# A change to a kernel

A Trainium2 kernel in Tile for eight cores. Each change is traced through the code before it is run; then its result is given, and at the end why.

## The inputs

From the reference program:

~~~python
D_MODEL = 1024
BATCH = 1
SEQ = 128
DEPTH = 4
DEC_BATCH = 1
DEC_SEQ = 512
PAST_LEN = 128
GRID_W = 64
N_MIXERS = 3
N_HEADS = 16
N_KV_HEADS = 4
HEAD_DIM = D_MODEL // N_HEADS
Q_PER_KV = N_HEADS // N_KV_HEADS
QKV_DIM = (N_HEADS + 2 * N_KV_HEADS) * HEAD_DIM
WINDOW = 128
BLOCK = 128
ROPE_THETA = 10000.0
POOL_WINDOWS = (2, 4, 8, 16)
N_POOL_GROUPS = 4
POOL_GROUP_DIM = D_MODEL // N_POOL_GROUPS
N_FFT_GROUPS = 4
FFT_GROUP_DIM = D_MODEL // N_FFT_GROUPS
D_FF = ((8 * D_MODEL // 3 + 127) // 128) * 128
CONV_W = 3
EPS = 1e-6
NEG_INF = -1e30
N_ATTN_LAYERS = (DEPTH + 2) // 3
N_POOL_LAYERS = (DEPTH + 1) // 3
N_FFT_LAYERS = DEPTH // 3
kernel_name = 'hybrid_diffusion_prefix_trunk_step'
_drawn_inputs = setup_float32
def setup_float32(seed: int = 0) -> dict:
    key = jax.random.key(0)
    ks = jax.random.split(key, 24)
    def nrm(k, shape, scale=1.0):
        return jax.random.normal(k, shape, jnp.float32) * scale
    cache_shape = (DEC_BATCH, N_ATTN_LAYERS, PAST_LEN, N_KV_HEADS, HEAD_DIM)
    return {
        'x_prompt': nrm(ks[0], (BATCH, SEQ, D_MODEL)),
        'x_sample': nrm(ks[1], (DEC_BATCH, DEC_SEQ, D_MODEL)),
        'cache_k': nrm(ks[2], cache_shape),
        'cache_v': nrm(ks[3], cache_shape),
        'c': nrm(ks[4], (DEC_BATCH, D_MODEL)),
        'c_ctx': nrm(ks[5], (D_MODEL,)),
        'norm_mix': 1.0 + nrm(ks[6], (DEPTH, D_MODEL), 0.1),
        'norm_ffn': 1.0 + nrm(ks[7], (DEPTH, D_MODEL), 0.1),
        'ada_w': nrm(ks[8], (DEPTH, D_MODEL, 6 * D_MODEL), 0.5 * D_MODEL ** -0.5),
        'ada_b': nrm(ks[9], (DEPTH, 6 * D_MODEL), 0.02),
        'attn_w_qkv': nrm(ks[10], (N_ATTN_LAYERS, D_MODEL, QKV_DIM), D_MODEL ** -0.5),
        'attn_q_norm': 1.0 + nrm(ks[11], (N_ATTN_LAYERS, HEAD_DIM), 0.1),
        'attn_k_norm': 1.0 + nrm(ks[12], (N_ATTN_LAYERS, HEAD_DIM), 0.1),
        'attn_sink': nrm(ks[13], (N_ATTN_LAYERS, N_HEADS)),
        'attn_w_o': nrm(ks[14], (N_ATTN_LAYERS, N_HEADS * HEAD_DIM, D_MODEL), (N_HEADS * HEAD_DIM) ** -0.5),
        'pool_w': nrm(ks[15], (N_POOL_LAYERS, N_POOL_GROUPS, POOL_GROUP_DIM, POOL_GROUP_DIM), POOL_GROUP_DIM ** -0.5),
        'pool_scale': 1.0 + nrm(ks[16], (N_POOL_LAYERS, D_MODEL), 0.1),
        'fnet_w': nrm(ks[17], (N_FFT_LAYERS, D_MODEL, D_MODEL), D_MODEL ** -0.5),
        'ffn_w_in': nrm(ks[18], (DEPTH, D_MODEL, 2 * D_FF), D_MODEL ** -0.5),
        'ffn_conv_w': nrm(ks[19], (DEPTH, CONV_W, 2 * D_FF), CONV_W ** -0.5),
        'ffn_conv_b': nrm(ks[20], (DEPTH, 2 * D_FF), 0.02),
        'ffn_w_out': nrm(ks[21], (DEPTH, D_FF, D_MODEL), D_FF ** -0.5),
    }
def setup_float32(seed=0):
    import zlib
    import numpy as np
    out = dict(_drawn_inputs(seed))
    spreads = {}
    factors = {'cache_k': 3.174, 'attn_q_norm': 8.0, 'attn_sink': 8.0, 'ffn_conv_b': 5.079}
    for name, (base, spread) in spreads.items():
        noise = np.random.default_rng([zlib.crc32(name.encode()), seed]).standard_normal(out[name].shape)
        drawn = base * np.exp(spread * noise) if base else spread * noise
        out[name] = __import__('jax').numpy.asarray(drawn.astype(out[name].dtype))
    for name, factor in factors.items():
        out[name] = (out[name] * factor).astype(out[name].dtype)
    return out
def setup_inputs():
    return {k: jnp.asarray(v).astype(jnp.bfloat16) for k, v in setup_float32(0).items()}
~~~

## The kernel

This version passes the check below. Parts that the changes do not touch are left out, as marked.

~~~python
import math
import numpy as np
import ml_dtypes
from concourse import mybir, bass
M8 = ("core_a", "core_b", "hbm")
ALU = mybir.AluOpType
ACT = mybir.ActivationFunctionType
AX = mybir.AxisListType
BF = mybir.dt.bfloat16
F32 = mybir.dt.float32
I32 = mybir.dt.int32
EPS = 1e-6
P = 128
CH = [(256, 0), (256, 0), (128, 1)]
# ... lines 15 to 80 left out
def kernel(tc, ins, outs):
    nc = tc.nc
    V, S, G, T, SP = nc.vector, nc.scalar, nc.gpsimd, nc.tensor, nc.sync
# ... lines 84 to 89 left out
    with st:
# ... lines 91 to 93 left out
        kp = st.enter_context(tc.sbuf_pool(name="work", bufs=2))
        sp = st.enter_context(tc.sbuf_pool(name="small", bufs=2))
# ... lines 96 to 103 left out
        ident = cp.tile([P, P], BF, name="ident")
        rows = cp.tile([64, P], BF, name="rows")
        scr = cp.tile([P, 8], F32, name="scr")
        V.memset(scr[:, bass.ds(pidv, 1)], 0.0)
        S.dma_start(out=rows[0:8, :], in_=ins["c"].rearrange("b (k p) -> (b k) p", p=P))
        S.dma_start(out=rows[8:16, :], in_=ins["c_ctx"].rearrange("(k p) -> k p", p=P))
        S.dma_start(out=ident[:], in_=tabs["ident"][:, :])
        S.dma_start(out=rows[16:40, :], in_=ins["ada_b"].rearrange("l (t p) -> (l t) p", p=P))
        S.dma_start(out=rows[40:44, :], in_=ins["norm_mix"][:, :])
        S.dma_start(out=rows[44:48, :], in_=ins["norm_ffn"][:, :])
        G.dma_start(out=rows[48:49, :], in_=ins["pool_scale"][:, :])
        adaw = {}
        def load_ada(l, mark=None):
            t = wp.tile([P, 8, 768], BF, name="adaw", tag="adaw", bufs=1)
            src = ins["ada_w"][l].rearrange("(k p) c -> p k c", p=P)
            w = 4 if l else 2
            for h in range(0, 8, w):
                load(t[:, h:h + w], src[:, h:h + w], mark)
            adaw[l] = t
        load_ada(0)
        xin = cp.tile([P, 5, P], BF, name="xin")
        G.dma_start(out=xin[:, 0:4, :], in_=ins["x_sample"][0].rearrange("(t p) c -> p t c", p=P))
        G.dma_start(out=xin[:, 4, :], in_=ins["x_prompt"][0])
# ... lines 127 to 202 left out
        NT = [n // P for n, _ in CH]
# ... lines 204 to 219 left out
        pt = ps([P, 64], BF, "tp", 1)
# ... lines 221 to 224 left out
        S.activation(out=csil[:].rearrange("p k c -> p c k"), in_=cols[:, 0:16].rearrange("p (c k) -> p c k", c=2), func=ACT.Silu)
# ... lines 226 to 228 left out
        def ada(l):
            ms = sp.tile([P, 6, 2], F32, name="ms", tag="ms")
            for h in range(2):
                pa = ps([P, 6, 2], F32, "mm", 3)
                for t in range(6):
                    for k in range(4):
                        T.matmul(pa[:, t, :], lhsT=adaw[l][:, 4 * h + k, t * P:(t + 1) * P], rhs=csil[:, 4 * h + k, :], start=(k == 0), stop=(k == 3))
                trig["ms", l] = V.tensor_tensor(out=ms[:], in0=pa[:], in1=(ms[:] if h else adab[:, l, :].unsqueeze(2).broadcast_to([P, 6, 2])), op=ALU.add)
            trig[l] = bcast(Mb[:, l], ms[:].rearrange("p t c -> p (t c)"), repeat="R p f -> S p R f")
            yield
        def ada_own(l):
            mv = Mb[:, l].rearrange("p r (t c) -> p (r t) c", c=2).rearrange("p (m j) c -> p m j c", m=6)
            o = cp.tile([P, 6, 2], F32, name=f"own{l}")
            V.tensor_copy(o[:].unsqueeze(2), mv[:, :, bass.ds(pidv, 1), :])
            gs = cp.tile([P, 2, 2], F32, name=f"gs{l}")
            for w in range(2):
                V.scalar_tensor_tensor(out=gs[:, w, :], in0=o[:, 3 * w + 1, :], scalar=1.0, in1=cols[:, 40 + 4 * w + l:41 + 4 * w + l].broadcast_to([P, 2]), op0=ALU.add, op1=ALU.mult)
            sh = cp.tile([P, 2, 8, 2], BF, name=f"sh{l}")
            own[l] = (o, gs, sh)
        def ada_shift(l):
            mv = Mb[:, l].rearrange("p r (t c) -> p (r t) c", c=2).rearrange("p (m j) c -> p m j c", m=6)
            V.tensor_copy(own[l][2][:], mv[:, 0::3, :, :])
        for _ in ada(0):
            pass
        xc = [cp.tile([P, n], F32, name=f"x{c}") for c, (n, _) in enumerate(CH)]
        load_rope(trig["ms", 0])
        sq0 = []
        pq0 = ps([P, 8], F32, "sc", 4)
        for c in range(3):
            for i in range(NT[c]):
                t = 2 * c + i
                pt = ps([P, P], BF, "mm", 3)
                T.transpose(pt[:], xin[:, t, :], ident[:])
                (V.tensor_copy if i == 0 else S.copy)(xc[c][:, i * P:(i + 1) * P], pt[:])
            sq = kp.tile([P, CH[c][0]], BF, name=f"sq{c}", tag=f"sq{c}")
            S.activation(out=sq[:], in_=xc[c][:], func=ACT.Square)
            sq0.append(sq)
        for c in range(3):
            for i in range(NT[c]):
# ... lines 268 to 271 left out
        def prep_rope(j):
            g3 = gq8[:, j, :].rearrange("p (h d) -> p h d", h=3)
            V.tensor_copy(g3[:, 0:2, :], gqk[:, j, 0, :].unsqueeze(1).broadcast_to([P, 2, 64]))
            V.tensor_scalar(out=g3[:, 2, :], in0=gqk[:, j, 1, :], scalar1=8.0, scalar2=None, op0=ALU.mult)
            g4 = gq8[:, j, :].rearrange("p (g s e) -> p g s e", s=2, e=16)
            gw = sp.tile([P, 192], BF, name="gw", tag="gw")
            w4 = gw[:].rearrange("p (g s e) -> p g s e", s=2, e=16)
            for s_ in range(2):
                V.tensor_copy(w4[:, :, s_, :], g4[:, :, 1 - s_, :])
            V.tensor_tensor(out=cg[:, j], in0=rope[:, 0].rearrange("p (t f) -> p t f", t=4), in1=gq8[:, j, :].unsqueeze(1).broadcast_to([P, 4, 192]), op=ALU.mult)
            V.tensor_tensor(out=sg_[:, j], in0=rope[:, 1].rearrange("p (t f) -> p t f", t=4), in1=gw[:].unsqueeze(1).broadcast_to([P, 4, 192]), op=ALU.mult)
# ... lines 283 to 285 left out
        def prep_attn():
            V.tensor_copy(sinks[:].unsqueeze(2), sink[:].rearrange("p j (k t) -> p j k t", t=2)[:, :, bass.ds(pidv, 1), :])
            V.tensor_scalar(out=nsink[:], in0=sinks[:], scalar1=-1.0, scalar2=None, op0=ALU.mult)
            for j in range(2):
                G.tensor_copy(ckin[:, j, 1, :], ckin[:, j, 0, :])
                pt = ps([P, P], BF, "tp", 1)
                T.transpose(pt[:], ckin[:, j].rearrange("p a d -> p (a d)"), ident[:])
# ... lines 293 to 295 left out
        def prep_conv():
            pt = ps([P, 3, 32], BF, "tp", 1)
            for t in range(3):
                T.transpose(pt[:, t, :], cw[:, t * P:(t + 1) * P], ident[0:32, 0:32])
# ... lines 300 to 302 left out
        def prep_ffn(l):
            sh = own[l][2]
            pw_ = ps([P, 6, 2], F32, "tp", 1)
            for mt in range(3):
                for h in range(2):
                    for k in range(8):
                        T.matmul(pw_[:, 2 * mt + h, :], lhsT=win[l][:, k, h, mt * P:(mt + 1) * P], rhs=sh[:, 1, k, :], start=(k == 0), stop=(k == 7))
            pad = kp.tile([P, 6, 2], BF, name="pad", tag="pad")
            V.tensor_scalar(out=pad[:], in0=pw_[:], scalar1=-1.0, scalar2=None, op0=ALU.mult)
            cb = kp.tile([P, 6, 2], F32, name="cb", tag="cb")
            cvv = convs[:].rearrange("p t (h l) -> p t h l", h=2)[:, :, :, l].unsqueeze(3).broadcast_to([P, 3, 2, 2])
            cbb = convc[:, :, 24:32].rearrange("p t (h l) -> p t h l", h=2)[:, :, :, l].unsqueeze(3).broadcast_to([P, 3, 2, 2])
            c4 = cb[:].rearrange("p (t h) c -> p t h c", h=2)
            V.tensor_tensor(out=c4, in0=pw_[:].rearrange("p (t h) c -> p t h c", h=2), in1=cvv, op=ALU.mult)
            V.tensor_tensor(out=c4, in0=c4, in1=cbb, op=ALU.add)
            ffc[l] = (pad, cb)
# ... lines 319 to 325 stand in the diff
                    V.tensor_scalar(out=dgs[l][:, 2 * mt + h, i, :], in0=ident[:], scalar1=convc[:, mt, q:q + 1], scalar2=None, op0=ALU.mult)
        bias = {}
        def prep_bias(l, j, conds=(0, 1)):
            sh = own[l][2]
            for cd in conds:
                pb = ps([P, 256], F32, "sc", 4)
                for k in range(8):
                    T.matmul(pb[:], lhsT=sh[:, 0, k, cd:cd + 1].broadcast_to([P, P]), rhs=wqkv[j][:, k, :], start=(k == 0), stop=(k == 7))
                b = kp.tile([P, 256], F32, name="qb", tag=f"rb{cd}", bufs=1)
                V.tensor_copy(b[:], pb[:])
                bias[j, cd] = b
                yield
        Wcs = cp.tile([P, 8, 256], BF, name="Wcs")
        def prep_fft():
            fv = fw[:].rearrange("p (g j) c -> p g j c", j=2)
            wv = Wcs[:].rearrange("p (g t) c -> p g t c", t=2)
            for ct in range(2):
                for s_ in range(2):
                    pf = ps([P, 4, P], F32, "sc", 4)
                    for jt in range(2):
                        T.matmul(pf[:], lhsT=dftD[:, jt, s_, ct * P:(ct + 1) * P], rhs=fv[:, :, jt, :], start=(jt == 0), stop=(jt == 1))
                    V.tensor_copy(wv[:, :, ct, s_ * P:(s_ + 1) * P], pf[:])
                    yield
        fsv = cp.tile([P, 2], F32, name="fsv")
        def prep_fsv(l):
            pv = ps([P, 2], F32, "tp", 1)
            for k in range(8):
                T.matmul(pv[:], lhsT=Wcs[:, k, 0:P], rhs=own[l][2][:, 0, k, :], start=(k == 0), stop=(k == 7))
            yield
            for cd, L in ((0, 512), (1, 128)):
                V.tensor_scalar(out=fsv[:, cd:cd + 1], in0=pv[:, cd:cd + 1], scalar1=math.sqrt(L / 256), scalar2=None, op0=ALU.mult)
        bg = []
        def fill(n):
            while n > 0 and bg:
                try:
                    next(bg[0])
                    n -= 1
                except StopIteration:
                    bg.pop(0)
        def drain():
            while bg:
                fill(1)
        mhalf = cp.tile([P, 8], F32, name="mhalf")
        V.memset(mhalf[:], -0.5)
        def rsqrt(out, v, w):
            G.tensor_tensor(out=out, in0=v, in1=mhalf[:, 0:w], op=ALU.pow)
# ... lines 372 to 374 left out
        def send_a(l, w, c):
            n, cd = CH[c]
            hf = kp.tile([P, WID[c] // 2], F32, name=f"hs{c}", tag=f"hs{c}")
            sq = kp.tile([P, n], BF, name=f"sq{c}", tag=f"sq{c}")
            S.activation(out=sq[:], in_=xc[c][:], func=ACT.Square)
            V.tensor_scalar(out=hf[:].bitcast(BF)[:, 0:n], in0=xc[c][:], scalar1=own[l][1][:, w, cd:cd + 1], scalar2=None, op0=ALU.mult)
            pend[c] = (hf, sq)
        def send_b(c):
            n, cd = CH[c]
            hf, sq = pend[c]
            g = gen[c]
            gen[c] ^= 1
            pq = ps([P, 2], F32, "tp", 1)
            for i in range(NT[c]):
                T.matmul(pq[:, i:i + 1], lhsT=sq[:, i * P:(i + 1) * P], rhs=ones[:], start=True, stop=True)
            V.tensor_scalar(out=hf[:, n // 2:], in0=pq[:, 0:NT[c]], scalar1=EPS / 8, scalar2=None, op0=ALU.add)
            cur[c] = Hb[g][c]
            return bcast(Hb[g][c][:], hf[:], repeat="R p f -> S p R f")
        def recv(c):
            n = CH[c][0]
            Hf = cur[c]
            v = sp.tile([P, NT[c]], F32, name="ssv", tag=f"ssv{c}")
            V.tensor_reduce(out=v[:], in_=Hf[:, :, n // 2:].rearrange("p r t -> p t r"), axis=AX.X, op=ALU.add)
            r = sp.tile([P, NT[c]], F32, name="rr", tag=f"rr{c}")
            rsqrt(r[:], v[:], NT[c])
            return Hf[:].bitcast(BF), r
        def add_x(c, psum, gain):
            V.scalar_tensor_tensor(out=xc[c][:], in0=psum, scalar=gain, in1=xc[c][:], op0=ALU.mult, op1=ALU.add)
        qkT, vt, ys = {}, {}, {}
        def qkv_mm(j, c, H):
            pq = ps([P, NT[c], 256], F32, "mm", 3)
            for i in range(NT[c]):
                for k in range(8):
                    T.matmul(pq[:, i, :], lhsT=H[:, k, i * P:(i + 1) * P], rhs=wqkv[j][:, k, :], start=(k == 0), stop=(k == 7))
            return pq
        class Post:
            def __init__(self, j, c, pqs, r):
                self.j, self.c, self.pqs, self.r = j, c, pqs, r
                self.nt = NT[c]
            def rotate(self):
                j, c, nt = self.j, self.c, self.nt
                cd = CH[c][1]
                self.qf = qf = kp.tile([P, nt, 256], BF, name="qf", tag=f"qf{nt}", bufs=2)
                for i in range(nt):
                    V.scalar_tensor_tensor(out=qf[:, i, :], in0=self.pqs[:, i, :], scalar=self.r[:, i:i + 1], in1=bias[j, cd][:], op0=ALU.mult, op1=ALU.add)
                self.sq = kp.tile([P, nt, 192], F32, name="qsq", tag=("zs0" if c == 0 else "zs1" if c == 1 else "zs2"), bufs=1)
                S.activation(out=self.sq[:], in_=qf[:, :, 0:192], func=ACT.Square)
                self.t1 = t1 = kp.tile([P, nt, 192], BF, name="rt1", tag="rt1", bufs=2)
                if cd == 1:
                    V.tensor_tensor(out=t1[:, 0, :], in0=qf[:, 0, 0:192], in1=gq8[:, j, :], op=ALU.mult)
                else:
                    t2 = kp.tile([P, nt, 192], BF, name="rt2", tag="rt2", bufs=2)
                    V.tensor_tensor(out=t1[:], in0=qf[:, :, 0:192], in1=cg[:, j, 2 * c:2 * c + nt, :], op=ALU.mult)
                    for i in range(nt):
                        for s_ in range(2):
                            q4 = qf[:, i, 0:192].rearrange("p (g s e) -> p g s e", s=2, e=16)
                            o4 = t2[:, i].rearrange("p (g s e) -> p g s e", s=2, e=16)
                            sn = sg_[:, j, 2 * c + i, :].rearrange("p (g s e) -> p g s e", s=2, e=16)
                            V.tensor_tensor(out=o4[:, :, s_, :], in0=q4[:, :, 1 - s_, :], in1=sn[:, :, s_, :], op=ALU.mult)
                    V.tensor_tensor(out=t1[:], in0=t1[:], in1=t2[:], op=ALU.add)
            def norms(self):
                nt = self.nt
                v = sp.tile([P, nt * 3], F32, name="qv", tag=f"qv{nt}")
# ... lines 438 to 452 stand in the diff
                    G.tensor_copy(self.kvs[:, 64:128], qf[:, 0, 192:256])
# ... lines 454 to 459 stand in the diff
                T.transpose(pt[:, 0:128], qk[:, i, 0:128], ident[:])
                T.transpose(pt[:, 128:256], qk[:, i, 128:256], ident[:])
                t = kp.tile([P, 256], BF, name="qkT", tag=f"qkT{2 * c + i}", bufs=1)
                (V.tensor_copy if i == 0 else S.copy)(t[:], pt[:])
                qkT[2 * c + i] = t
        def at_keys(j, t):
# ... lines 466 to 474 left out
        os_t = {}
        def at_mm(j, t):
# ... lines 477 to 479 left out
            for h in range(2):
                hs = slice(64 * h, 64 * h + 64)
                sc = ps([P, nk * P], F32, "sc", 4)
                for a, (kt, _, mk) in enumerate(keys):
                    T.matmul(sc[:, a * P:(a + 1) * P], lhsT=qkT[t][hs, 0:128], rhs=kt[hs, :], start=True, stop=(mk is None))
                    if mk is not None:
                        T.matmul(sc[:, a * P:(a + 1) * P], lhsT=ident[:], rhs=masks[:, mk, :], start=False, stop=True)
                scs.append(sc)
            att[t] = dict(keys=keys, scs=scs)
        def at_max(j, t):
            d = att[t]
            nk = len(d["keys"])
            mx = sp.tile([P, 2], F32, name="mx", tag="mx")
            nm = sp.tile([P, 2], F32, name="nm", tag="nm", bufs=3)
            d["es"] = es = sp.tile([P, 2], F32, name="es", tag="es", bufs=3)
            d["den"] = den = sp.tile([P, 2], F32, name="den", tag="den", bufs=3)
            d["prs"] = []
            for h in range(2):
                V.tensor_reduce(out=mx[:, h:h + 1], in_=d["scs"][h][:], axis=AX.X, op=ALU.max)
                V.scalar_tensor_tensor(out=nm[:, h:h + 1], in0=mx[:, h:h + 1], scalar=ys[t][1][:, h:h + 1], in1=nsink[:, j, h:h + 1], op0=ALU.mult, op1=ALU.min)
                pr = kp.tile([P, 512], BF, name="pr", tag="pr", bufs=4)
                S.activation(out=pr[:, 0:nk * P], in_=d["scs"][h][:], func=ACT.Exp, bias=nm[:, h:h + 1], scale=ys[t][0][:, h:h + 1], accum_out=den[:, h:h + 1])
                d["prs"].append(pr)
            V.tensor_tensor(out=es[:], in0=sinks[:, j, :], in1=nm[:], op=ALU.add)
        def at_exp(t):
            S.activation(out=att[t]["es"][:], in_=att[t]["es"][:], func=ACT.Exp)
        def at_pt(t):
            d = att[t]
            nk = len(d["keys"])
            d["pT"] = []
            for h in range(2):
                pt = ps([P, 512], BF, "mm", 3)
                for a in range(nk):
                    T.transpose(pt[:, a * P:(a + 1) * P], d["prs"][h][:, a * P:(a + 1) * P], ident[:])
                pT = kp.tile([P, 512], BF, name="pT", tag="pT", bufs=3)
                (V.tensor_copy if h == 0 else S.copy)(pT[:, 0:nk * P], pt[:, 0:nk * P])
                d["pT"].append(pT)
        def at_pv(t):
# ... lines 518 to 520 left out
            po = ps([P, P], F32, "mm", 3)
            for h in range(2):
                for a, (_, vv, _m) in enumerate(d["keys"]):
                    T.matmul(po[:, 64 * h:64 * h + 64], lhsT=d["pT"][h][:, a * P:(a + 1) * P], rhs=vv, start=(a == 0), stop=(a == nk - 1))
            V.tensor_tensor(out=den[:], in0=den[:], in1=es[:], op=ALU.add)
            V.reciprocal(den[:], den[:])
            on = kp.tile([P, P], BF, name="on", tag="on")
            V.tensor_tensor(out=on[:].rearrange("p (h d) -> p h d", h=2), in0=po[:].rearrange("p (h d) -> p h d", h=2), in1=den[:].unsqueeze(2).broadcast_to([P, 2, 64]), op=ALU.mult)
            d["on"] = on
# ... lines 530 to 536 stand in the diff
            if i == NT[c] - 1:
                bcast(Ob[c][:], os_t[c][:], repeat="R p f -> S p R f")
        def wo_mm(j, c):
            pm_ = ps([P, CH[c][0]], F32, "mm", 3)
# ... lines 541 to 627 stand in the diff
            at_mm(j, 4)
            at_max(j, 4)
            at_exp(4)
            yield
            at_pt(4)
            yield
# ... lines 634 to 639 stand in the diff
            pm_ = wo_mm(j, 2)
            add_x(2, pm_[:], own[l][0][:, 2, 1:2])
            send_a(l, 1, 2)
            for i_out, off in ((2, 0), (3, 64)):
                SP.dma_start(out=outs[i_out][0, j], in_=KV[j][:].rearrange("p (g b) f -> p g b f", b=2)[:, :, 0, off:off + 64])
            yield
            send_b(2)
            yield
        def tok_mm(H, i, W, w, r, t, eng):
# ... lines 649 to 655 stand in the diff
                V.tensor_scalar(out=y[:, 0:w], in0=py[:], scalar1=r[:, i:i + 1], scalar2=None, op0=ALU.mult)
            return y
        MS = (("mm", 3), ("sc", 4))
        gp = cp.tile([P, 2], F32, name="gp")
        def pool_mm(c, ys):
            po = ps([P, CH[c][0]], F32, "mm", 3)
            if c == 2:
                T.matmul(po[:], lhsT=ys[4][:, 0:P], rhs=pm[:, 2048:2176], start=True, stop=True)
            else:
                tin = (0, 1, 2) if c == 0 else (1, 2, 3)
                for a, t in enumerate(tin):
                    T.matmul(po[:], lhsT=ys[t][:, 0:P], rhs=pm[:, 512 * t + 256 * c:512 * t + 256 * c + 256], start=(a == 0), stop=(a == 2))
            return po
        def fft_mm(c, ys):
            po = ps([P, CH[c][0]], F32, "mm", 3)
            if c == 2:
                for s_ in range(2):
                    T.matmul(po[:], lhsT=ys[4][:, s_ * P:(s_ + 1) * P], rhs=dftL[:, 4096 + 128 * s_:4224 + 128 * s_], start=(s_ == 0), stop=(s_ == 1))
            else:
                for t in range(4):
                    for s_ in range(2):
                        off = (t * 2 + s_) * 512 + 256 * c
                        T.matmul(po[:], lhsT=ys[t][:, s_ * P:(s_ + 1) * P], rhs=dftL[:, off:off + 256], start=(t == 0 and s_ == 0), stop=(t == 3 and s_ == 1))
            return po
        def fft_shift(l, c):
            cd = CH[c][1]
            if c != 1:
                V.scalar_tensor_tensor(out=xc[c][:, 0:1], in0=fsv[:, cd:cd + 1], scalar=own[l][0][:, 2, cd:cd + 1], in1=xc[c][:, 0:1], op0=ALU.mult, op1=ALU.add)
        MIX = {1: (pool_mm, Wp, 128), 2: (fft_mm, Wcs, 256)}
        def mix_s(l):
            mm, W, w = MIX[l]
            if l == 1:
                V.tensor_scalar(out=gp[:], in0=own[l][0][:, 2, :], scalar1=cols[:, 48:49], scalar2=None, op0=ALU.mult)
# ... lines 689 to 704 stand in the diff
                fft_shift(l, 2)
            gain = gp[:, 1:2] if l == 1 else own[l][0][:, 2, 1:2]
            H, r = recv(2)
            ys = {4: tok_mm(H, 0, W, w, r, 4, 0)}
            yield
            po = mm(2, ys)
            add_x(2, po[:], gain)
            send_a(l, 1, 2)
            yield
            sent[0] = send_b(2)
            yield
        sent = [None]
        us = [cp.tile([P, 6, 514], BF, name="us0"), cp.tile([P, 6, 130], BF, name="us1")]
# ... lines 718 to 734 stand in the diff
                self.n, self.cd = CH[c]
# ... lines 736 to 743 stand in the diff
                H = cur[self.c][:].bitcast(BF)
                pu = ps([P, self.n], F32, *MS[m % 2])
                for k in range(8):
                    i = T.matmul(pu[:], lhsT=win[self.l][:, k, m % 2, (m // 2) * P:(m // 2 + 1) * P], rhs=H[:, k, 0:self.n], start=(k == 0), stop=(k == 7))
                if m < 1:
                    self.late.append((m, pu))
                elif m == 1:
                    pr = ps([P, self.n], F32, "mm", 3)
                    for e in range(2):
                        T.matmul(pr[:], lhsT=onesb[:], rhs=self.D[:, e].rearrange("p t q -> p (t q)"), start=(e == 0), stop=(e == 1))
                    S.copy(self.rb[:], pr[:])
# ... lines 755 to 760 left out
        def conv(l, c, mt):
            n, cd = CH[c]
            base = 1 + (256 if c == 1 else 0)
            pad, cb = ffc[l]
            dg = dgs[l]
            pc = ps([P, 2, n], F32, "sc", 4)
            for h in range(2):
                m = 2 * mt + h
                for i in range(3):
                    T.matmul(pc[:, h, :], lhsT=dg[:, m, i, :], rhs=us[cd][:, m, base - 1 + i:base - 1 + i + n], start=(i == 0), stop=(i == 2))
            sg = kp.tile([P, 256], BF, name="sg", tag="sg", bufs=2)
            S.activation(out=sg[:, 0:n], in_=pc[:, 0, :], func=ACT.Silu, bias=cb[:, 2 * mt, cd:cd + 1])
            V.scalar_tensor_tensor(out=acts[c][:, mt, :], in0=pc[:, 1, :], scalar=cb[:, 2 * mt + 1, cd:cd + 1], in1=sg[:, 0:n], op0=ALU.add, op1=ALU.mult)
        zs_t = {}
        def down(l, c, mo):
            n, cd = CH[c]
            if mo == 0:
                zs_t[c] = kp.tile([P, 8, n], BF, name="zs", tag=f"zs{c}", bufs=1)
            pd = ps([P, n], F32, *MS[mo % 2])
            for kk in range(3):
                kpn = P if kk < 2 else 96
                T.matmul(pd[:], lhsT=wout[l][0:kpn, kk, mo * P:(mo + 1) * P], rhs=acts[c][0:kpn, kk, :], start=(kk == 0), stop=(kk == 2))
            (S.copy if mo % 2 else V.tensor_copy)(zs_t[c][:, mo, :], pd[:])
            if mo == 7:
                bcast(Zb[c][:], zs_t[c][:], rearrange="R p S f -> S p R f")
        def zsum(l, c):
            n, cd = CH[c]
            pz = ps([P, n], F32, "mm", 3)
            for k in range(8):
                T.matmul(pz[:], lhsT=ident[:], rhs=Zb[c][:, k, :], start=(k == 0), stop=(k == 7))
# ... lines 791 to 815 stand in the diff
                if m == 3:
                    conv(l, 0, 0)
                elif m == 5:
                    conv(l, 0, 1)
            conv(l, 0, 2)
            fill(1)
            conv(l, 1, 0)
            fill(1)
            conv(l, 1, 1)
            fill(1)
            for mo in range(4):
                down(l, 0, mo)
            fill(1)
            conv(l, 1, 2)
# ... lines 830 to 864 stand in the diff
            for mt in range(3):
                conv(l, 2, mt)
                yield
            for mo in range(0, 8, 2):
                down(l, 2, mo)
                down(l, 2, mo + 1)
                yield
        def z_p(l):
            zsum(l, 2)
            send_a(l + 1, 0, 2)
            yield
            send_b(2)
            yield
        def store(c):
            cd = CH[c][1]
            for i in range(NT[c]):
                t = 2 * c + i
                pt = ps([P, P], F32, "mm", 3)
                T.transpose(pt[:], xc[c][:, i * P:(i + 1) * P], identf[:])
                ft = kp.tile([P, P], BF, name="ft", tag="ft")
                (V.tensor_copy if i == 0 else S.copy)(ft[:], pt[:])
                F = Ob[c][:].rearrange("p a b -> p (a b)")[:, i * 1024:(i + 1) * 1024]
                bcast(F.rearrange("p (r f) -> p r f", r=8), ft[:], repeat="R p f -> S p R f")
                dst = outs[1][0, t * P:(t + 1) * P, :] if cd == 0 else outs[0][0]
                SP.dma_start(out=dst, in_=F)
        def nop(n):
            for i in range(n):
                yield
        ada_own(0)
        for c, (n, cd) in enumerate(CH):
            hf = kp.tile([P, WID[c] // 2], F32, name=f"hs{c}", tag=f"hs{c}")
            V.tensor_scalar(out=hf[:].bitcast(BF)[:, 0:n], in0=xc[c][:], scalar1=own[0][1][:, 0, cd:cd + 1], scalar2=None, op0=ALU.mult)
            V.tensor_scalar(out=hf[:, n // 2:], in0=pq0[:, 2 * c:2 * c + NT[c]], scalar1=EPS / 8, scalar2=None, op0=ALU.add)
            gen[c] ^= 1
            cur[c] = Hb[0][c]
            mk = bcast(Hb[0][c][:], hf[:], repeat="R p f -> S p R f")
            if c == 0:
                first = mk
        ada_shift(0)
        for _ in prep_bias(0, 0, (0,)):
            pass
        load_small(first)
        prep_rope(0)
        load_wo(0, mk)
        load_conv(mk)
        load_ffn(0, mk)
        load_ada(1, mk)
# ... lines 912 to 918 stand in the diff
            prep_rope(1)
            yield
        def hk0(m):
            load_ffn(1, m)
        def ld0():
            load_ada(2, sent[0])
            yield
# ... lines 926 to 939 stand in the diff
        def late2():
# ... lines 941 to 953 stand in the diff
~~~

## The check

Each version is built for the chip and then run in the instruction-level simulator with its race detector on. The run must end, and the outputs must be finite and agree with the reference within bounds. A version can fail by a data race, a semaphore race, a deadlock, NaN or inf, wrong values, a read of memory that it has not written, or a refusal by the build. The simulator fills memory that was never written with NaN and refuses most reads of bytes that still belong to an earlier tile. Tile gives a tile its slot at its first write; tiles of one tag take their slots in the order in which the code first writes them, while other ready work may be reordered; a deadlock over slots is found when the kernel is built. The race detector takes semaphore waits and drains, with what follows from them, as order. Queue order serves between TensorE's matmuls and transposes, except in the row-tile case below; on another engine it does not order a compute instruction's write after an earlier compute instruction's read, whatever the distance. It also counts as data races, when nothing orders them, two engines on one PSUM bank and 32-partition quadrant, reads included; two matmuls from different row tiles of one tiling mode into one bank and quadrant; and two Pool instructions in which different Q7 cores both read or both write the same 16 partitions, the cores being counted from each operand's start partition. A wait on an engine's compute instruction covers its earlier compute instructions. Most reads of SBUF or PSUM bytes last written under another tensor's name are refused, padding included.

## Change 1, to the kernel above

~~~diff
--- before.py
+++ after.py
@@ -319,7 +319,7 @@
         dgs = {}
         def prep_dg(l, mt):
             if mt == 0:
-                dgs[l] = kp.tile([P, 6, 3, P], BF, name="dg", tag="dg", bufs=1)
+                dgs[l] = kp.tile([P, 6, 3, P], BF, name="dg", tag="dg", bufs=2)
             for h in range(2):
                 for i in range(3):
                     q = 12 * h + 3 * l + i
@@ -438,15 +438,17 @@
                 V.tensor_reduce(out=v[:].rearrange("p (t h) -> p t h", t=nt), in_=self.sq[:].rearrange("p t (h d) -> p t h d", h=3), axis=AX.X, op=ALU.add)
                 V.tensor_scalar(out=v[:], in0=v[:], scalar1=64 * EPS, scalar2=None, op0=ALU.add)
                 self.ri = kp.tile([P, nt, 3], F32, name="qr", tag=f"qr{self.c}")
-                rsqrt(self.ri[:].rearrange("p t h -> p (t h)"), v[:], nt * 3)
+                v3 = v[:].rearrange("p (t h) -> p t h", h=3)
+                m3 = mhalf[:, 0:2 * nt].rearrange("p (t h) -> p t h", t=nt)
+                G.tensor_tensor(out=self.ri[:, :, 2:3], in0=v3[:, :, 2:3], in1=m3[:, :, 0:1], op=ALU.pow)
+                G.tensor_tensor(out=self.ri[:, :, 0:2], in0=v3[:, :, 0:2], in1=m3, op=ALU.pow)
                 self.qk = kp.tile([P, nt, 256], BF, name="qk", tag=f"qk{nt}", bufs=2)
                 S.copy(self.qk[:, :, 0:128], self.t1[:, :, 0:128])
             def scale(self):
                 c, nt, qk, ri, qf = self.c, self.nt, self.qk, self.ri, self.qf
                 for i in range(nt):
                     V.tensor_scalar(out=qk[:, i, 128:256].rearrange("p (a d) -> p a d", a=2), in0=self.t1[:, i, 128:192].unsqueeze(1).broadcast_to([P, 2, 64]), scalar1=ri[:, i, 2:3], scalar2=None, op0=ALU.mult)
-                yn = kp.tile([P, nt, 2], F32, name="yn", tag=f"yn{c}")
-                V.tensor_scalar(out=yn[:], in0=ri[:, :, 0:2], scalar1=-1.0, scalar2=None, op0=ALU.mult)
+                yn = self.yn = kp.tile([P, nt, 2], F32, name="yn", tag=f"yn{c}")
                 if c == 2:
                     self.kvs = kp.tile([P, 128], BF, name="kvs", tag="kvs")
                     G.tensor_copy(self.kvs[:, 0:64], qk[:, 0, 128:192])
@@ -454,6 +456,8 @@
                 for i in range(nt):
                     vt[2 * c + i] = qf[:, i, 192:256]
                     ys[2 * c + i] = (ri[:, i, 0:2], yn[:, i, :])
+            def negate(self):
+                V.tensor_scalar(out=self.yn[:], in0=self.ri[:, :, 0:2], scalar1=-1.0, scalar2=None, op0=ALU.mult)
         def qkv_tr(c, qk):
             for i in range(NT[c]):
                 pt = ps([P, 256], BF, "mm", 3)
@@ -530,7 +534,7 @@
         def at_out(t):
             c, i = (t // 2, t % 2)
             if i == 0:
-                os_t[c] = kp.tile([P, CH[c][0]], BF, name="os", tag=f"os{c}")
+                os_t[c] = kp.tile([P, CH[c][0]], BF, name="os", tag=f"os{c}", bufs=1)
             pt = ps([P, P], BF, "tp", 1)
             T.transpose(pt[:], att[t]["on"][:], ident[:])
             V.tensor_copy(os_t[c][:, i * P:(i + 1) * P], pt[:])
@@ -541,87 +545,84 @@
             for k in range(8):
                 T.matmul(pm_[:], lhsT=wo[j][:, k, :], rhs=Ob[c][:, k, :], start=(k == 0), stop=(k == 7))
             return pm_
-        def attn_s(l, j):
+        def attn_s(l, j, F):
             g = own[l][0][:, 2, 0:1]
             H0, r0 = recv(0)
+            a = Post(j, 0, qkv_mm(j, 0, H0), r0)
+            fill(F[0])
             H1, r1 = recv(1)
-            if j == 0:
-                prep_rope(0)
-            a = Post(j, 0, qkv_mm(j, 0, H0), r0)
             b = Post(j, 1, qkv_mm(j, 1, H1), r1)
-            fill(1)
+            fill(F[1])
             a.rotate()
             a.norms()
+            S.activation(out=scr[:, 1:2], in_=mhalf[:, 0:1], func=ACT.Exp)
             b.rotate()
-            S.activation(out=scr[:, 1:2], in_=mhalf[:, 0:1], func=ACT.Exp)
             if j == 0:
                 prep_attn()
             a.scale()
             b.norms()
+            fill(F[2])
             qkv_tr(0, a.qk)
             at_mm(j, 0)
-            fill(1)
+            fill(F[3])
             b.scale()
+            a.negate()
             at_max(j, 0)
             at_exp(0)
             qkv_tr(1, b.qk)
-            if j == 0:
-                fill(1)
+            fill(F[4])
             at_mm(j, 1)
+            b.negate()
             at_max(j, 1)
             at_exp(1)
             at_pt(0)
             at_mm(j, 2)
-            fill(1)
+            fill(F[5])
             at_max(j, 2)
             at_exp(2)
             at_pt(1)
             at_pv(0)
-            if j == 1:
-                fill(1)
+            fill(F[6])
             at_mm(j, 3)
             at_max(j, 3)
             at_exp(3)
             at_pt(2)
             at_pv(1)
             at_out(0)
-            if j == 1:
-                fill(1)
+            fill(F[7])
             at_out(1)
             at_pv(2)
             at_pt(3)
-            if j == 1:
-                fill(1)
+            fill(F[8])
             at_out(2)
             at_pv(3)
             if j == 0:
                 prep_conv()
             at_out(3)
-            fill(1)
+            fill(F[9])
             pa = wo_mm(j, 0)
             add_x(0, pa[:], g)
             send_a(l, 1, 0)
-            prep_dg(l, 0)
-            fill(1)
+            fill(F[10])
             send_b(0)
+            fill(F[11])
             pb = wo_mm(j, 1)
-            fill(1)
             add_x(1, pb[:], g)
             send_a(l, 1, 1)
-            prep_dg(l, 1)
-            drain()
+            prep_ffn(l)
             send_b(1)
+            prep_dg(l, 0)
         def attn_p(j):
             H, r = recv(2)
-            if j == 0:
-                for _ in prep_bias(0, 0, (1,)):
-                    pass
+            for _ in prep_bias(3 * j, j, (1,)):
+                pass
             p = Post(j, 2, qkv_mm(j, 2, H), r)
             yield
             p.rotate()
             p.norms()
             yield
             p.scale()
+            p.negate()
             yield
             qkv_tr(2, p.qk)
             yield
@@ -634,6 +635,7 @@
             at_pv(4)
             yield
             at_out(4)
+            yield
             bcast(KV[j][:], p.kvs[:], repeat="R p f -> S p R f")
             yield
         def out_p(l, j):
@@ -649,7 +651,7 @@
             py = ps([P, w], F32, *MS[t % 2])
             for k in range(8):
                 T.matmul(py[:], lhsT=H[:, k, i * P:(i + 1) * P], rhs=W[:, k, :], start=(k == 0), stop=(k == 7))
-            y = kp.tile([P, 256], BF, name="y", tag=f"y{t}", bufs=1)
+            y = kp.tile([P, 256], BF, name="y", tag=("pT" if t == 4 else "pr"), bufs=(3 if t == 4 else 4))
             if eng == 0:
                 S.activation(out=y[:, 0:w], in_=py[:], func=ACT.Copy, scale=r[:, i:i + 1])
             else:
@@ -689,16 +691,27 @@
             else:
                 fft_shift(l, 0)
             gain = gp[:, 0:1] if l == 1 else own[l][0][:, 2, 0:1]
-            hr = [recv(0), recv(1)]
-            ys = {t: tok_mm(hr[t // 2][0], t % 2, W, w, hr[t // 2][1], t, t % 2) for t in range(4)}
+            ys = {}
+            H, r = recv(0)
+            for t in range(2):
+                ys[t] = tok_mm(H, t, W, w, r, t, t % 2)
+            fill(2)
+            H, r = recv(1)
+            for t in range(2):
+                ys[2 + t] = tok_mm(H, t, W, w, r, 2 + t, t % 2)
             fill(1)
-            for c in range(2):
-                po = mm(c, ys)
-                add_x(c, po[:], gain)
-                send_a(l, 1, c)
+            po = mm(0, ys)
+            add_x(0, po[:], gain)
+            send_a(l, 1, 0)
+            po = mm(1, ys)
+            send_b(0)
+            add_x(1, po[:], gain)
+            send_a(l, 1, 1)
             fill(1)
-            send_b(0)
             send_b(1)
+            prep_ffn(l)
+            prep_dg(l, 0)
+            fill(2)
         def mix_p(l):
             mm, W, w = MIX[l]
             if l == 2:
@@ -718,17 +731,6 @@
         acts = [cp.tile([P, 3, CH[c][0]], BF, name=f"act{c}") for c in range(3)]
         def edges(l, cd):
             V.tensor_copy(us[cd][:, :, 0::us[cd].shape[2] - 1], ffc[l][0][:, :, cd:cd + 1].broadcast_to([P, 6, 2]))
-        def scale_diag(c):
-            H, r = recv(c)
-            rh = sp.tile([P, NT[c]], BF, name="rh", tag=f"rh{c}")
-            V.tensor_copy(rh[:], r[:])
-            rl = sp.tile([P, NT[c]], F32, name="rl", tag=f"rl{c}")
-            V.tensor_tensor(out=rl[:], in0=r[:], in1=rh[:], op=ALU.subtract)
-            D = kp.tile([P, 2, NT[c], P], BF, name="rD", tag=f"zs{c}", bufs=1)
-            for e, sc in enumerate((r, rl)):
-                for i in range(NT[c]):
-                    V.tensor_scalar(out=D[:, e, i, :], in0=ident[:], scalar1=sc[:, i:i + 1], scalar2=None, op0=ALU.mult)
-            return H, D
         class Up:
             def __init__(self, l, c):
                 self.l, self.c = l, c
@@ -736,8 +738,18 @@
                 self.base = 1 + (256 if c == 1 else 0)
                 self.rb = kp.tile([P, self.n], F32, name="rb", tag=f"rb{c}", bufs=1)
                 self.late = []
+            def norm(self):
+                self.r = recv(self.c)[1]
             def diag(self):
-                self.D = scale_diag(self.c)[1]
+                c, r = self.c, self.r
+                rh = sp.tile([P, NT[c]], BF, name="rh", tag=f"rh{c}")
+                V.tensor_copy(rh[:], r[:])
+                rl = sp.tile([P, NT[c]], F32, name="rl", tag=f"rl{c}")
+                V.tensor_tensor(out=rl[:], in0=r[:], in1=rh[:], op=ALU.subtract)
+                self.D = kp.tile([P, 2, NT[c], P], BF, name="rD", tag=f"zs{c}", bufs=1)
+                for e, sc in enumerate((r, rl)):
+                    for i in range(NT[c]):
+                        V.tensor_scalar(out=self.D[:, e, i, :], in0=ident[:], scalar1=sc[:, i:i + 1], scalar2=None, op0=ALU.mult)
             def evac(self, m, pu):
                 V.tensor_tensor(out=us[self.cd][:, m, self.base:self.base + self.n], in0=pu[:], in1=self.rb[:], op=ALU.mult)
             def step(self, m):
@@ -791,25 +803,27 @@
             add_x(c, pz[:], own[l][0][:, 5, cd:cd + 1])
         def ffn_s(l, up_bg, tail_bg, hook=None, mid=None):
             u0, u1 = Up(l, 0), Up(l, 1)
-            if l in (1, 2):
-                prep_dg(l, 0)
-            u0.diag()
-            prep_ffn(l)
+            u0.norm()
             for m in range(6):
+                if m == 1:
+                    u0.diag()
                 i = u0.step(m)
-                if m == 0 and hook:
-                    hook(i)
-                if m == 2:
-                    u1.diag()
+                if m == 0:
+                    if hook:
+                        hook(i)
                     bg.extend(up_bg)
-                    if l in (1, 2):
-                        prep_dg(l, 1)
-                if m == 3:
-                    prep_dg(l, 2)
+                if m == 1:
+                    u1.norm()
                 if m > 1:
                     fill(1)
+                if m == 3:
+                    u1.diag()
+                if m == 4:
+                    prep_dg(l, 1)
             for m in range(6):
                 u1.step(m)
+                if m == 1:
+                    prep_dg(l, 2)
                 if m == 2:
                     edges(l, 0)
                 fill(1)
@@ -830,35 +844,39 @@
             fill(1)
             for mo in range(4, 8):
                 down(l, 0, mo)
-            drain()
-            if mid:
+            if l < 3:
+                drain()
                 mid()
+                bg.extend(tail_bg)
             for mo in range(8):
                 down(l, 1, mo)
-            bg.extend(tail_bg)
+                if mo == 5 and l < 3:
+                    fill(1)
             zsum(l, 0)
             if l == 3:
+                fill(1)
+                store(0)
                 fill(2)
-                store(0)
-                fill(4)
                 zsum(l, 1)
-                fill(2)
+                fill(1)
                 store(1)
                 drain()
                 return
             send_a(l + 1, 0, 0)
+            fill(1)
+            send_b(0)
             fill(2)
-            send_b(0)
-            fill(4)
             zsum(l, 1)
             send_a(l + 1, 0, 1)
+            fill(1)
+            send_b(1)
             fill(2)
-            send_b(1)
-            drain()
         def ffn_p(l):
             edges(l, 1)
             u = Up(l, 2)
+            u.norm()
             u.diag()
+            yield
             for m in range(6):
                 u.step(m)
                 yield
@@ -912,7 +930,7 @@
         load_pool(mk)
         load_fft(mk)
         bg.append(attn_p(0))
-        attn_s(0, 0)
+        attn_s(0, 0, (0, 1, 0, 1, 1, 1, 0, 0, 1, 0, 1, 1))
         def prep0():
             prep_pool()
             yield
@@ -926,14 +944,14 @@
         def out_p0():
             yield from out_p(0, 0)
             sent[0] = None
-        ffn_s(0, [out_p(0, 0), ada(1), prep0()], [ffn_p(0)], hk0, lambda: ((ada_own(1), ada_shift(1)), load_ada(2, mk)))
+        ffn_s(0, [nop(1), out_p(0, 0), ada(1), prep0()], [ffn_p(0)], hk0, lambda: ((ada_own(1), ada_shift(1)), load_ada(2, mk)))
         mix_s(1)
         def hk1(m):
             load_ffn(2, m)
         def late1():
             load_ada(3, sent[0])
             yield
-        ffn_s(1, [z_p(0), ada(2), nop(3), mix_p(1), late1()], [ffn_p(1), prep_fft(), prep_fsv(2)], hk1, lambda: (ada_own(2), ada_shift(2)))
+        ffn_s(1, [z_p(0), ada(2), nop(3), mix_p(1), late1()], [prep_fft(), prep_fsv(2), ffn_p(1)], hk1, lambda: (ada_own(2), ada_shift(2)))
         mix_s(2)
         def hk2(m):
             load_ffn(3, m)
@@ -941,13 +959,13 @@
             load_qkv(1, sent[0])
             load_wo(1, sent[0])
             yield
-        ffn_s(2, [z_p(1), ada(3), nop(3), mix_p(2), late2()], [ffn_p(2), prep_bias(3, 1)], hk2, lambda: (ada_own(3), ada_shift(3)))
-        bg.extend([z_p(2), attn_p(1)])
-        attn_s(3, 1)
+        ffn_s(2, [z_p(1), ada(3), nop(3), mix_p(2), late2()], [prep_bias(3, 1, (0,)), ffn_p(2)], hk2, lambda: (ada_own(3), ada_shift(3)))
+        bg.extend([nop(2), z_p(2), nop(3), attn_p(1)])
+        attn_s(3, 1, (1, 3, 4, 2, 1, 1, 1, 1, 2, 2, 1, 1))
         def last():
             yield from ffn_p(3)
             zsum(3, 2)
             yield
             store(2)
             yield
-        ffn_s(3, [out_p(3, 1)], [last()])
+        ffn_s(3, [out_p(3, 1), nop(3), last()], [])
~~~

### Trace

1. Hunks in order.
- `dg`: bufs 1 to 2.
- `norms`: one pow becomes two Pool pows on strided views of `v` and `mhalf`. The write of `yn` moves out of `scale` into `negate`.
- `os{c}`: bufs 2 to 1.
- `attn_s`: fills come from a tuple `F`. One `prep_rope(0)` and the final `drain()` go. `prep_ffn` and `prep_dg(l, 0)` come to the end.
- `attn_p`: `prep_bias` for condition 1 in both layers, plus one more yield.
- `y`: moves to tags `pr` and `pT`.
- `mix_s`: reordered; calls `prep_ffn` and `prep_dg(l, 0)`.
- `Up`: `norm` and `diag` split.
- `ffn_s`: fills move, and no drain ends it for l < 3.
- Top level: new lists, nops and `F` tuples.

2. The pows. `v3` is [P, nt, 3]. `m3 = mhalf[:, 0:2 * nt]` is [P, nt, 2], at most 4 of the 8 columns set by `V.memset(mhalf[:], -0.5)`. The outputs are columns 2 and 0:2 of `ri`, so every element is written. All operands are SBUF F32 starting at partition 0, which Pool accepts, and the core split is the same for each.

3. Is `yn` read before it is written? `at_max` reads `ys[t][1]`. `a.negate()` stands before `at_max(j, 0)`. `b.negate()` stands after `at_mm(j, 1)`, and tile 2 first needs it in `at_max(j, 2)`. `p.negate()` follows `p.scale()` directly. The write precedes each read.

4. `attn_s(0)`. `F` sums to 7. `attn_p(0)` runs: bias and qkv at F[1], rotate at F[3], scale at F[4], transpose at F[5], scores and max at F[8], `at_pt(4)` at F[10], `at_pv(4)` at F[11].
PSUM tag `mm` (3): a, b and p hold one bank each, and `a.rotate` and `b.rotate` free two before `qkv_tr(0)`.
`rt1` (2): a's tile is last read in `a.scale`, which precedes p's rotate at F[3].
`pr` (4): at F[8], `at_pt(3)` has already been written in the code.
`es`/`den` (3): at F[8] only tiles 3 and 4 are live.
`at_out(4)` and the KV broadcast remain; they head `bg` in `ffn_s(0)`, before `out_p(0, 0)` reads `Ob[2]`.
The removed `prep_rope(0)` has a twin after `load_small(first)`.

5. `pT` (3): `at_pt(1)` takes the fourth tile, which needs `at_pv(0)` to free the first. The transposes go to PSUM, and `po` takes the third `mm` bank, so PE can reach `at_pv(0)`. No fill falls between those two calls.

6. What is left over after `ffn_s(0)`? `ffn_p` yields 1 + 6 + 3 + 4 times on its printed loops. The tail fills are 1, 1, 2, 1, 2 = 7: diag and six steps. `mix_s(1)` gives 2 + 1 + 1 + 2 = 6: three convs and three down pairs. The last pair runs in `ffn_s(1)` at m = 2, ahead of `z_p(0)`, which is later in `bg`.

7. Does that overlap damage layer tables? `prep_ffn(1)` and `prep_dg(1, 0)` come while `ffn_p(0)` is unfinished. `dg`, `pad` and `cb` have two buffers each (`kp` has bufs=2), so layers 0 and 1 coexist. Layer 2 takes layer 0's slots, last read in `conv(0, 2, 2)`, traced in `mix_s(1)`. Layer 3 takes layer 1's, last read in `ffn_s(2)`. No third layer is live at once.

8. `hk1` loads layer 2's weights at m = 0 while `down(0, 2, 6)` and `down(0, 2, 7)` come at m = 2. The tags behind `wout` are left out. With two slots the load would wait for those matmuls, which need `acts[2]` and `wout[0]` and nothing from the load. No cycle shows. `hk2` is alike with `ffn_p(1)`, whose last down comes at u1's m = 1.

9. `fsv`. In the tail of `ffn_s(1)`, fills 1 to 4 run `prep_fft` and 5 reaches `prep_fsv`'s yield. Fill 6 resumes it, writes both columns, ends it and starts `ffn_p(1)`; fill 7 runs step 0. So `fft_shift(2, 0)` finds `fsv` written. Step 0's PSUM tile stays in `late` on `mm` across the first two `tok_mm` calls, leaving two `mm` banks, enough for one `tok_mm` tile and the later `pr`.

10. `y`. Four sample tiles take the four `pr` slots; the layer-0 probabilities were last read in `at_pt(4)`. Layer 2's follow layer 1's matmuls. The prompt's tile uses `pT`. Reads stay within `0:w`, so no foreign padding is touched.

11. `Up`. `u0.diag()` is called just before `u0.step(1)`, which reads `D`. `u1.norm()` runs at m = 1 and `u1.diag()` at m = 3, before u1's steps. `prep_dg(l, 1)` and `prep_dg(l, 2)` precede conv(l, 0, 1) at u1's m = 5 and conv(l, 0, 2). `zs{c}` and `rb{c}` change owner in code order, since each earlier owner's last read is already traced.

12. Layer 3. `prep_bias(3, 1, (0,))` is the first tail item of `ffn_s(2)`, so `bias[1, 0]` precedes `a.rotate`; `mid` has run `ada_own(3)` and `ada_shift(3)`. `F` sums to 20: 8 finish `ffn_p(2)`, then 2 nops, 2 for `z_p(2)`, 3 nops, and 5 for `attn_p(1)`. `recv(2)` therefore follows `send_b(2)`. Four attention stages spill into `ffn_s(3)`, then `out_p(3, 1)`, nops, `last()`. By its convs every `dgs[3]` block is written, and `drain()` ends the list.

13. Remote buffers. `Hb` has two generations. A core sends chunk c only after results computed from its earlier H, so a peer's write two rounds on follows the reads. `Zb` and `Ob` follow the same chain; `store` reuses `Ob` only after `zsum`, which needs every core's down. The internals of `bcast` are left out.

14. Space. `dg` adds 6·3·128·2 = 4608 B. `os` gives back 512 + 512 + 256 = 1280 B and five `y` tags 5·512 = 2560 B. Net +768 B; the total cannot be formed from the printed lines.

15. No fault is found. The riskiest new access is `ffn_p(l)` reading its `dg` and `cb` after the next layer's are written; `bufs=2` on `dg` and `kp`'s two buffers close it. A pass is expected, with leftover risk in unseen slot counts (deadlock) and in space.

Verdict before the run: it passes the check (chance of passing: 77 in 100).

### Result

The version deadlocked.

~~~text
concourse.bass_interp.DeadlockException: Deadlock detected!
Tile ps_tp_2146 (needed by I-2147, InstMatmult from kernel.py::389) is waiting for a slot of tag 'tp' of pool 'psum' (bufs=1); all of that tag's slots are held by ps_tp_2137.
If the tiles on a line above must be live at the same time, raise bufs= for their tag or give some of them another tag.
Core 0, ins I-2148, InstMatmult from kernel.py::389 deadlocked waiting for instruction I-2147, InstMatmult from kernel.py::389 to start in instruction I-2148
Core 0, ins I-2149, InstTensorScalarPtr from kernel.py::390 deadlocked waiting for instruction I-2147, InstMatmult from kernel.py::389 to complete in instruction I-2149
Core 0, ins I-2149, InstTensorScalarPtr from kernel.py::390 deadlocked waiting for instruction I-2148, InstMatmult from kernel.py::389 to complete in instruction I-2149
Core 0, ins I-2150, InstRemoteDMABroadcastHostgenTriggerAnt from kernel.py::217 deadlocked waiting for instruction I-2149, InstTensorScalarPtr from kernel.py::390 to complete in instruction I-2150
Core 0, ins I-2151, InstRemoteWaitInc from kernel.py::218 deadlocked waiting for instruction I-2150, InstRemoteDMABroadcastHostgenTriggerAnt from kernel.py::217 to complete in instruction I-2151
Core 0, ins I-2152, InstTensorScalarPtr from kernel.py::356 deadlocked waiting for instruction I-2149, InstTensorScalarPtr from kernel.py::390 to start in instruction I-2152
Core 0, ins I-2153, InstTensorScalarPtr from kernel.py::356 deadlocked waiting for instruction I-2152, InstTensorScalarPtr from kernel.py::356 to start in instruction I-2153
Core 0, ins I-2154, InstTensorCopy from kernel.py::733 deadlocked waiting for instruction I-2153, InstTensorScalarPtr from kernel.py::356 to start in instruction I-2154
Core 0, ins I-2157, InstTensorReduce from kernel.py::397 deadlocked waiting for instruction I-2154, InstTensorCopy from kernel.py::733 to start in instruction I-2157
Core 0, ins I-2159, InstTenso
~~~

## Trying a fix

`ps_tp_2146` (I-2147 and I-2148, `send_b` matmuls at line 389) cannot get the single `tp` slot held by `ps_tp_2137`. The numbers fit `prep_fsv`: eight matmuls, 2138 to 2145, fill `pv`; I-2152 and I-2153 (line 356) read it, but wait for I-2149 of `send_b`. The message is cut later. In `ffn_s(1)` the tail now lists `prep_fft()` first and ends without a drain. Fills one to four run it; the fifth, between `send_a(l + 1, 0, 1)` and `send_b(1)`, stops at `prep_fsv`'s yield with `pv` unread. A repair must free `pv` before any yield. Moving the yield behind both reads does so and keeps every fill count. The other printed generators leave no `tp` tile unread at a yield; `mm` tiles held in `attn_p` and `Up` fit three slots.

~~~diff
--- before.py
+++ after.py
@@ -352,7 +352,7 @@
             for k in range(8):
                 T.matmul(pv[:], lhsT=Wcs[:, k, 0:P], rhs=own[l][2][:, 0, k, :], start=(k == 0), stop=(k == 7))
-            yield
             for cd, L in ((0, 512), (1, 128)):
                 V.tensor_scalar(out=fsv[:, cd:cd + 1], in0=pv[:, cd:cd + 1], scalar1=math.sqrt(L / 256), scalar2=None, op0=ALU.mult)
+            yield
         bg = []
         def fill(n):
~~~

Both reads of `pv` now precede `send_b(1)`, so the `tp` slot is free for it. The number of yields and every later fill stay the same, and no tile or byte is added; `fsv` is written before `fft_shift`. Recounting `ffn_s(2)`, `attn_s(3, 1)` and `ffn_s(3)` shows no tag beyond its slots. Hidden loads, the weights' slots in `hk2`, and races never reached by the failed build remain the risk. Chance of passing: 77 in 100.

The patched version passed the check.

The run confirms that `pv` caused the deadlock and that the moved yield removes it with every fill count kept; none of the layer tables, weight slots or space that the forecast feared failed. It gives up no part of the change, only the chance to trace other work between `pv`'s matmuls and its reads. Freeing `pv` before any yield was one remedy, not the only one: it is enough that nothing which needs the slot is traced between the matmuls and the reads, or that `pv` stands under a tag with a free slot. No other printed place needs mending. The patched version was not run on a chip. The patch cures the fault.

## Why change 1 failed

With `bufs=1`, the next tile of the tag cannot be written until the holder's accessors are done. The message shows the slot held, and it shows that `pv`'s readers, I-2152 and I-2153 on VectorE, wait behind I-2149, the `V.tensor_scalar` of `send_b(1)`, which itself waits for the matmuls that need the slot. That closes the cycle.

The yield also stood in the kernel before the change. There `ffn_p(1)` came first and eight fills preceded `send_b(1)`, fewer than its 13 yields; the closing `drain()` then resumed `prep_fsv` at once, with nothing traced in between.

On a chip. The build stops while the instructions are being ordered, so no program exists and nothing reaches a chip.

The trace in hindsight. Step 9 went wrong. It counted correctly that "5 reaches `prep_fsv`'s yield" and "Fill 6 resumes it", but asked only whether `fsv` is written before `fft_shift`, and weighed only `mm` slots. It never asked what takes a `tp` slot between fills 5 and 6. Setting the `ps([P, 2], F32, "tp", 1)` of `prep_fsv` and that of `send_b` beside the fill sequence that step 6 had already listed (1, 1, 2, 1, 2) would have shown the cycle before the run.

Step 15's riskiest access, the layer tables on two buffers, was therefore the wrong place; the patched version passes with those tables as they are. Its leftover deadlock risk was put on unseen slot counts, although this slot count is printed. The other fill counts, 7 and 20 for `F` and 14 yields for `ffn_p`, recount as stated.

To carry over. When a change reorders background generators or the fills that step them, list each pool tile that a generator holds across a `yield` with its tag and slot count. Where code traced before the resumption needs more slots of that tag than the held tiles leave, check that the held tiles' remaining readers do not wait, by data or by order on their engine, for the work that needs the slot.
